# A change to a kernel

A Trainium2 kernel in Tile for eight cores. Each change is traced through the code before it is run; then its result is given, and at the end why.

## The inputs

From the reference program:

~~~python
D_MODEL = 1024
BATCH = 1
SEQ = 1024
DEPTH = 2
N_A_LAYERS = DEPTH // 2
N_B_LAYERS = DEPTH - N_A_LAYERS
CONV_WIDTH = 31
N_HEADS = 8
HEAD_DIM = D_MODEL // N_HEADS // 2
V_DIM = 2 * HEAD_DIM
QK_WIDTH = N_HEADS * 2 * HEAD_DIM
V_WIDTH = N_HEADS * V_DIM
D_FF = -(-(8 * D_MODEL) // (3 * 256)) * 256
Q_BLOCK = 128
EPS = 1e-6
kernel_name = "yoco_conformer_diffattn_alibi"
_drawn_inputs = setup_float32
def setup_float32(seed: int = 0) -> dict:
    key = jax.random.key(0)
    ks = iter(jax.random.split(key, 32))
    f32 = jnp.float32
    def nrm(shape, scale):
        return jax.random.normal(next(ks), shape, f32) * scale
    def gain(shape):
        return 1.0 + nrm(shape, 0.02)
    D = D_MODEL
    return {
        "x": nrm((BATCH, SEQ, D), 1.0),
        "conv_norm_g": gain((N_A_LAYERS, D)),
        "pw1_w": nrm((N_A_LAYERS, D, 2 * D), D ** -0.5),
        "pw1_b": nrm((N_A_LAYERS, 2 * D), 0.02),
        "dw_w": nrm((N_A_LAYERS, CONV_WIDTH, D), CONV_WIDTH ** -0.5),
        "dw_b": nrm((N_A_LAYERS, D), 0.02),
        "conv_ln_g": gain((N_A_LAYERS, D)),
        "conv_ln_b": nrm((N_A_LAYERS, D), 0.02),
        "pw2_w": nrm((N_A_LAYERS, D, D), D ** -0.5),
        "pw2_b": nrm((N_A_LAYERS, D), 0.02),
        "kv_norm_g": gain((D,)),
        "w_k": nrm((D, QK_WIDTH), D ** -0.5),
        "w_v": nrm((D, V_WIDTH), D ** -0.5),
        "attn_norm_g": gain((N_B_LAYERS, D)),
        "w_q": nrm((N_B_LAYERS, D, QK_WIDTH), D ** -0.5),
        "lambda_q1": nrm((N_B_LAYERS, HEAD_DIM), 0.1),
        "lambda_k1": nrm((N_B_LAYERS, HEAD_DIM), 0.1),
        "lambda_q2": nrm((N_B_LAYERS, HEAD_DIM), 0.1),
        "lambda_k2": nrm((N_B_LAYERS, HEAD_DIM), 0.1),
        "subln_g": gain((N_B_LAYERS, V_DIM)),
        "w_o": nrm((N_B_LAYERS, V_WIDTH, D), V_WIDTH ** -0.5),
        "ffn_norm_g": gain((DEPTH, D)),
        "ffn_w1": nrm((DEPTH, D, D_FF), D ** -0.5),
        "ffn_w3": nrm((DEPTH, D, D_FF), D ** -0.5),
        "ffn_w2": nrm((DEPTH, D_FF, D), D_FF ** -0.5),
        "final_norm_g": gain((D,)),
    }
def setup_float32(seed=0):
    import zlib
    import numpy as np
    out = dict(_drawn_inputs(seed))
    spreads = {}
    factors = {'conv_norm_g': 3.462,
     'pw1_b': 2.898,
     'conv_ln_g': 2.968,
     'conv_ln_b': 3.198,
     'kv_norm_g': 4.477,
     'attn_norm_g': 6.401,
     'lambda_k2': 4.003,
     'subln_g': 6.205,
     'ffn_norm_g': 2.88,
     'final_norm_g': 2.812}
    for name, (base, spread) in spreads.items():
        noise = np.random.default_rng([zlib.crc32(name.encode()), seed]).standard_normal(out[name].shape)
        drawn = base * np.exp(spread * noise) if base else spread * noise
        out[name] = __import__('jax').numpy.asarray(drawn.astype(out[name].dtype))
    for name, factor in factors.items():
        out[name] = (out[name] * factor).astype(out[name].dtype)
    return out
def setup_inputs():
    return {k: jnp.asarray(v).astype(jnp.bfloat16) for k, v in setup_float32(0).items()}
~~~

## The kernel

This version passes the check below.

~~~python
import math
from contextlib import ExitStack
import ml_dtypes
import numpy as np
from concourse import bass, mybir
from concourse.libnrt import PhysicalAddress, get_dma_mask_from_physical
from concourse.replica_groups import logical_to_physical_core_id
BF = mybir.dt.bfloat16
F32 = mybir.dt.float32
HF = mybir.dt.float16
ACT = mybir.ActivationFunctionType
ALU = mybir.AluOpType
POOL = mybir.EngineType.Pool
CHIP = [list(range(8))]
D = 1024
KB = 8
T = 128
HALO = 30
TH = T + HALO
UX = T + 28
FFH = 1408
NFB = 11
EPS = 1e-6
LAMBDA_INIT = 0.8 - 0.6 * math.exp(-0.3)
NEG = -1.0e30
def input_shard_spec():
    return {
        "ffn_w1": (None, None, "hbm"),
        "ffn_w3": (None, None, "hbm"),
        "ffn_w2": (None, "hbm", None),
    }
def _percore():
    t = np.zeros((8, 128, 12), np.float32)
    for c in range(8):
        sl = 2.0 ** (-(c + 1.0))
        t[c, :, 0] = 0.0 if c < 1 else 1.0
        t[c, :, 9] = -sl
    return t
def _dist():
    p = np.arange(128, dtype=np.float32)[:, None]
    y = np.arange(1024, dtype=np.float32)[None, :]
    d = y - 896 - p
    return np.where(d <= 0, d, NEG).astype(np.float32)
def _consts():
    c = np.zeros((128, 288), np.float32)
    c[:, 0:128] = np.eye(128)
    for j in range(4):
        c[32 * j : 32 * j + 32, 128:160] = np.eye(32)
    c[:, 160:288] = 1.0
    return c.astype(ml_dtypes.bfloat16)
def kernel(tc, ins, outs):
    nc = tc.nc
    percore = nc.inline_tensor(_percore(), name="percore_tab")
    dist_t = nc.inline_tensor(_dist(), name="dist_tab")
    const_t = nc.inline_tensor(_consts(), name="const_tab")
    with (
        tc.sbuf_pool(name="sb", bufs=1) as sb,
        tc.sbuf_pool(name="wp", bufs=18) as wp,
        tc.sbuf_pool(name="wk", bufs=2) as wk,
        tc.psum_pool(name="pbig", bufs=2) as pbig,
        tc.psum_pool(name="ptp", bufs=4) as ptp,
        ExitStack() as es,
    ):
        ctr = [0]
        def uid():
            ctr[0] += 1
            return ctr[0]
        def big():
            return pbig.tile([128, 2, 512], F32, tag="big", name=f"big{uid()}")
        def bank():
            return ptp.tile([128, 512], F32, tag="tp", name=f"b{uid()}")
        def tpt(shape, dt=HF):
            return ptp.tile(shape, dt, tag="tp", name=f"tp{uid()}")
        def small(n=1):
            return wk.tile([128, n], F32, tag=f"sm{n}", bufs=8, name=f"sm{uid()}")
        recv_x = [sb.tile([128, KB + 1, T], HF, name=f"recv_x{i}") for i in range(2)]
        recv_p = [sb.tile([128, D], HF, name=f"recv_p{i}") for i in range(2)]
        recv_q = sb.tile([128, 8, T], HF, name="recv_q")
        recv_k = sb.tile([128, 8, T], HF, name="recv_k")
        recv_v = sb.tile([128, 8, T], HF, name="recv_v")
        recv_o = sb.tile([128, 8, T], HF, name="recv_o")
        recv_out = sb.tile([128, 4, 8, 256], BF, name="recv_out")
        cc = es.enter_context(
            tc.collective(
                replica_groups=CHIP,
                shared_outs=[t[:] for t in (*recv_x, *recv_p, recv_q, recv_k, recv_v, recv_o, recv_out)],
                sems=12,
            )
        )
        sems = cc.sems
        es.enter_context(tc.manual_schedule())
        sy = nc.sync
        cb = sb.tile([128, 288], BF, name="cb")
        nc.scalar.dma_start(out=cb[:, 0:160], in_=const_t[:, 0:160])
        nc.scalar.preload_act_table(ACT.Silu)
        def wt():
            return wp.tile([128, 2048], BF, tag="w", name=f"w{uid()}")
        def wload(src, after=None):
            t = wt()
            n = src.shape[1] * src.shape[2]
            v = t[:, :n].rearrange("p (k n) -> p k n", k=src.shape[1])
            ld = sy.dma_start(out=v, in_=src)
            if after is not None:
                tc.add_manual_dep(
                    ld.ins, after.ins.name, mybir.DependencyInfo(mybir.DependencyClass.Sync, mybir.DependencyReason.DATA), reason="keep the exchange clear"
                )
            return v
        wrm = sb.tile([128, 512], BF, name="wrm")
        nc.vector.memset(wrm[:], 0.0)
        pw1 = ins["pw1_w"][0].rearrange("(k p) n -> p k n", p=128)
        w_gate0 = wt().rearrange("p (k n) -> p k n", k=KB)
        sy.dma_start(out=w_gate0[:, 0:4, :], in_=pw1[:, 0:4, 1024:1280])
        pid = sy.partition_id()
        xin = ins["x"][0].rearrange("(c p) n -> c p n", p=T)
        xb = sb.tile([128, D], BF, tag="xb", name="xb")
        xh = sb.tile([HALO, D], BF, tag="part", name="xh")
        sy.dma_start(out=xb[:], in_=xin[bass.ds(pid, 1)].rearrange("o p n -> (o p) n"))
        sy.dma_start(out=xh[:], in_=xin[bass.ds((pid + 7) % 8, 1), T - HALO :, :].rearrange("o p n -> (o p) n"))
        ident = cb[:, 0:128]
        istk = cb[:, 128:160]
        ones = cb[:, 160:288]
        dwq = sb.tile([8, 4 * D], BF, tag="shC", name="dwq")
        dwv = dwq[:].rearrange("q (g j c) -> q g j c", g=32, j=4)
        dw = ins["dw_w"][0]
        va = sb.tile([24, 128], BF, name="va")
        rows = sb.tile([1, 2048], BF, tag="shR", name="rows")
        nc.vector.memset(dwv[:, :, 3, :], 0.0)
        nc.gpsimd.dma_start(out=va[0:8, :], in_=ins["conv_norm_g"][0].rearrange("(k p) -> k p", p=128))
        nc.gpsimd.dma_start(out=va[8:24, :], in_=ins["pw1_b"][0].rearrange("(k p) -> k p", p=128))
        for j in range(4):
            n = 8 if j < 3 else 7
            nc.scalar.dma_start(out=dwv[:n, :, j, :], in_=dw[j : j + 4 * (n - 1) + 1 : 4, :].rearrange("q (g c) -> q g c", c=32))
        ident16 = sb.tile([128, 128], HF, name="ident16")
        nc.vector.tensor_copy(ident16[:], ident)
        id32 = sb.tile([128, 128], HF, name="id32")
        nc.vector.tensor_scalar(id32[:], ident, 32.0, None, op0=ALU.mult)
        ones16 = sb.tile([128, 128], HF, name="ones16")
        nc.gpsimd.memset(ones16[:], 1.0)
        hmask = sb.tile([128, TH], HF, name="hmask")
        nc.gpsimd.memset(hmask[:], 1.0)
        uh = sb.tile([128, 8, 160], HF, tag="shU", name="uh")
        nc.gpsimd.memset(uh[:, :, TH:], 0.0)
        mhalf = sb.tile([128, 1], F32, name="mhalf")
        nc.gpsimd.memset(mhalf[:], -0.5)
        vecs = sb.tile([128, 128], BF, name="vecs")
        nc.gpsimd.memset(vecs[:], 0.0)
        sy.dma_start(out=w_gate0[:, 4:8, :], in_=pw1[:, 4:8, 1024:1280])
        w_pw1 = []
        for c in range(4):
            pair = [w_gate0] if c == 0 else [wload(pw1[:, :, 1024 + 256 * c : 1280 + 256 * c])]
            w_pw1.append(pair + [wload(pw1[:, :, 256 * c : 256 * c + 256])])
            if c == 0:
                pc = sb.tile([128, 12], F32, name="pc")
                sy.dma_start(out=pc[:], in_=percore[bass.ds(pid, 1), :, :].rearrange("o p f -> (o p) f"))
        nc.gpsimd.dma_start(out=rows[:, 0:1024], in_=ins["dw_b"][0:1, :])
        nc.gpsimd.dma_start(out=cb[:, 160:], in_=const_t[:, 160:])
        vsrc = [
            (ins["conv_ln_g"][0], 8),
            (ins["conv_ln_b"][0], 8),
            (ins["ffn_norm_g"][0], 8),
            (ins["ffn_norm_g"][1], 8),
            (ins["kv_norm_g"], 8),
            (ins["attn_norm_g"][0], 8),
            (ins["subln_g"][0], 1),
        ]
        off, r0 = [], 0
        for ap, n in vsrc:
            off.append(r0)
            r0 += n
        LG, LB, FG0, FG1, KVG, AG, SG = off
        def rows_w(ap, after=None):
            return [wload(ap[:, 2 * c : min(ap.shape[1], 2 * c + 2), :], after) for c in range((ap.shape[1] + 1) // 2)]
        def cols_w(ap, lo, hi, after=None):
            return [wload(ap[:, 4 * kh : 4 * kh + 4, lo:hi], after) for kh in range(2)]
        for (ap, n), r0 in zip(vsrc, off):
            sy.dma_start(out=vecs[r0 : r0 + n, :], in_=ap.rearrange("(k p) -> k p", p=128))
        sy.dma_start(out=rows[:, 1024:2048], in_=ins["pw2_b"][0:1, :])
        dist = sb.tile([128, D], F32, name="dist")
        sy.dma_start(out=dist[:], in_=dist_t[:, :])
        w_pw2 = rows_w(ins["pw2_w"][0].rearrange("(k p) n -> p k n", p=128))
        def ffn_up_w(l, c, after=None):
            lo, hi = 512 * c, min(FFH, 512 * c + 512)
            return [cols_w(ins[nm][l].rearrange("(k p) n -> p k n", p=128), lo, hi, after) for nm in ("ffn_w1", "ffn_w3")]
        up0 = [ffn_up_w(0, c) for c in range(3)]
        lamv = sb.tile([128, 4, 64], BF, name="lamv")
        for i, nm in enumerate(("lambda_q1", "lambda_k1", "lambda_q2", "lambda_k2")):
            sy.dma_start(out=lamv[:, i, :], in_=ins[nm][0:1, :].broadcast_to([128, 64]))
        fgb = sb.tile([128, D], BF, name="fgb")
        wqkv = {}
        def load_mid(after):
            dn = rows_w(ins["ffn_w2"][0].rearrange("(k p) n -> p k n", p=128), after)
            sy.dma_start(out=fgb[:], in_=ins["final_norm_g"][None, :].broadcast_to([128, D]))
            for nm in ("w_q", "w_k"):
                load_qkv(nm)
            return (dn,)
        def load_qkv(nm, after=None):
            src = (ins[nm][0] if nm == "w_q" else ins[nm]).rearrange("(k p) n -> p k n", p=128)
            wqkv[nm] = [cols_w(src, 512 * c, 512 * c + 512, after) for c in range(2)]
        w_o = []
        def load_late(after):
            load_qkv("w_v", after)
            w_o.extend(rows_w(ins["w_o"][0].rearrange("(k p) n -> p k n", p=128)))
        CG = [(0, 512), (512, 768), (768, 1024)]
        def sq(acc, src, eng, init=0.0):
            n = src.shape[1]
            junk = wk.tile([128, 512], HF, tag="junk" + eng, name=f"junk{uid()}")
            jv = junk[: src.shape[0], :n]
            if eng == "a":
                nc.scalar.activation(jv, src, ACT.Square, accum_out=acc)
            else:
                nc.vector.tensor_tensor_reduce(jv, src, src, 1.0, init, ALU.mult, ALU.add, acc)
        def inv_sqrt(total, np_=128):
            rs = small()
            nc.gpsimd.tensor_tensor(rs[:np_, :], total[:np_, :], mhalf[:np_, :], op=ALU.pow)
            return rs
        def diag(rs, np_=128):
            dg = wk.tile([128, 128], HF, tag="dg", name=f"dg{uid()}")
            nc.vector.tensor_scalar(dg[:np_, :np_], id32[:np_, :np_], rs[:np_, :], None, op0=ALU.mult)
            return dg
        def norm_T1(src, rs):
            dg = diag(rs)
            parts = [(0, 4, big()[:, 0, :]), (4, 7, big()[:, 0, :]), (7, 8, bank()[:])]
            res = []
            for k0, k1, t in parts:
                v = t.rearrange("p (k t) -> p k t", t=128)
                for k in range(k0, k1):
                    nc.tensor.matmul(v[:, k - k0, :], src[:, 128 * k : 128 * k + 128], dg[:], start=True, stop=True)
                res.append((k0, k1, v[:, : k1 - k0, :]))
            return res
        def bcol(ap, n):
            return ap.unsqueeze(2).broadcast_to([128, ap.shape[1], n])
        def bmid(ap, n):
            return ap.unsqueeze(1).broadcast_to([128, n, ap.shape[1]])
        def warm(n, w=None):
            ps = tpt([128, 512], F32)
            for _ in range(n):
                nc.tensor.matmul(ps[:], wrm[:, 0:128] if w is None else w, wrm[:], start=True, stop=True)
        warm(9)
        vpa = tpt([128, 24], BF)
        nc.tensor.transpose(vpa[:], va[:], ident[0:24, 0:24])
        xa_, xb_, xt_, ha_, hb_, ht_ = (small() for _ in range(6))
        sq(xb_[:], xb[:, 512:1024], "v", EPS * D)
        ca = sb.tile([128, 24], F32, name="ca")
        nc.vector.tensor_copy(ca[:], vpa[:])
        hb = sb.tile([128, 8], F32, name="hb")
        nc.vector.tensor_scalar(hb[:], ca[:, 16:24], 0.5, None, op0=ALU.mult)
        xnT = sb.tile([128, KB, TH], HF, tag="shX", name="xnT")
        tA, tB, tH = big(), big(), bank()
        for i, t in enumerate((tA, tB)):
            for k in range(4 * i, 4 * i + 4):
                nc.tensor.matmul(t[:, 0, 128 * (k % 4) : 128 * (k % 4) + 128], xb[:, 128 * k : 128 * k + 128], ident, start=True, stop=True)
        for k in range(8):
            nc.tensor.matmul(tH[:, HALO * k : HALO * k + HALO], xh[:, 128 * k : 128 * k + 128], ident[:HALO, :HALO], start=True, stop=True)
        warm(2)
        sq(xa_[:], xb[:, 0:512], "a")
        nc.vector.tensor_tensor(xnT[:, 0:4, HALO:], tA[:, 0, :].rearrange("p (k t) -> p k t", t=128), bcol(ca[:, 0:4], 128), op=ALU.mult)
        for k in range(4, 8):
            nc.scalar.activation(xnT[:, k, HALO:], tB[:, 0, 128 * (k % 4) : 128 * (k % 4) + 128], ACT.Copy, scale=ca[:, k : k + 1])
        nc.vector.tensor_tensor(xnT[:, :, :HALO], tH[:, : 8 * HALO].rearrange("p (k t) -> p k t", t=HALO), bcol(ca[:, 0:8], HALO), op=ALU.mult)
        nc.gpsimd.tensor_tensor(xt_[:], xa_[:], xb_[:], op=ALU.add)
        rs_x = inv_sqrt(xt_)
        sq(ha_[:HALO, :], xh[:, 0:512], "a")
        sq(hb_[:HALO, :], xh[:, 512:1024], "v", EPS * D)
        nc.gpsimd.tensor_tensor(ht_[:HALO, :], ha_[:HALO, :], hb_[:HALO, :], op=ALU.add)
        rs_h = inv_sqrt(ht_, HALO)
        wr = sb.tile([128, 32, 8], BF, name="wr")
        def wr_rows():
            for g in range(32):
                nc.tensor.matmul(wr_ps[:, g, :], dwq[:, 128 * g : 128 * g + 128], ident[0:8, 0:8], start=True, stop=True)
            nc.vector.tensor_scalar(wr[:], wr_ps, 0.5, None, op0=ALU.mult)
        dg_x = diag(rs_x)
        dg_h = diag(rs_h, HALO)
        rx_ps = tA[:, 1, :]
        wr_ps = tB[:, 1, 0:256].rearrange("p (g q) -> p g q", q=8)
        RX = sb.tile([128, TH], HF, name="RX")
        def rx_rows():
            nc.tensor.matmul(rx_ps[:, HALO:TH], ones16[:], dg_x[:], start=True, stop=True)
            nc.tensor.matmul(rx_ps[:, :HALO], ones16[:HALO, :], dg_h[:HALO, :HALO], start=True, stop=True)
            nc.vector.tensor_copy(RX[:], rx_ps[:, :TH])
        wd = sb.tile([128, 32, 8, 32], HF, tag="shA", name="wd")
        def wd_part(eng, i):
            g0 = 4 * i
            eng.tensor_tensor(
                wd[:, g0 : g0 + 4].rearrange("p g q c -> p (g q) c"),
                wr[:, g0 : g0 + 4].rearrange("p g q -> p (g q)").unsqueeze(2).broadcast_to([128, 32, 32]),
                istk.unsqueeze(1).broadcast_to([128, 32, 32]),
                op=ALU.mult,
            )
        nc.gpsimd.tensor_scalar(hmask[:, :HALO], hmask[:, :HALO], pc[:, 0:1], None, op0=ALU.mult)
        u4 = sb.tile([128, 32, UX], HF, tag="shB", name="u4")
        cps, rps = big(), big()
        cn0 = sb.tile([128, 512], HF, name="cn0")
        def glu_mm(b, s_):
            ps = bank()
            w = w_pw1[b // 2][1 - s_]
            for k in range(KB):
                nc.tensor.matmul(ps[:, :TH], w[:, k, 128 * (b % 2) : 128 * (b % 2) + 128], xnT[:, k, :], start=(k == 0), stop=(k == KB - 1))
            return ps
        def glu_out(b, gate, val):
            gt = wk.tile([128, TH], HF, tag="gt", name=f"gt{b}")
            nc.vector.tensor_tensor(gt[:], gate[:, :TH], RX[:], op=ALU.mult)
            th = wk.tile([128, TH], HF, tag="th", name=f"th{b}")
            nc.scalar.activation(th[:], gt[:], ACT.Tanh, scale=0.5, bias=hb[:, b : b + 1])
            vt = wk.tile([128, TH], HF, tag="vt", name=f"vt{b}")
            nc.vector.tensor_tensor(vt[:], val[:, :TH], RX[:], op=ALU.mult)
            th1 = wk.tile([128, TH], HF, tag="th1", name=f"th1{b}")
            nc.vector.scalar_tensor_tensor(th1[:], th[:], 1.0, hmask[:], op0=ALU.add, op1=ALU.mult)
            nc.vector.scalar_tensor_tensor(uh[:, b, :TH], vt[:], ca[:, 8 + b : 9 + b], th1[:], op0=ALU.add, op1=ALU.mult)
        def replicate(b):
            if b == 6:
                rb = [bank(), bank()]
                dst = [t[:] for t in rb]
            else:
                dst = [rps[:, 0, :], rps[:, 1, :]]
            for rp in range(2):
                for r in range(2):
                    r32 = 32 * (2 * rp + r)
                    for j in range(4):
                        nc.tensor.matmul(
                            dst[rp][32 * j : 32 * j + 32, r * UX : r * UX + UX], ident16[:, r32 : r32 + 32], uh[:, b, j : j + UX], start=True, stop=True
                        )
            if b == 6:
                for rp in range(2):
                    (nc.scalar.copy if rp else nc.vector.tensor_copy)(
                        u4[:, 4 * b + 2 * rp : 4 * b + 2 * rp + 2, :].rearrange("p g x -> p (g x)"), dst[rp][:, 0 : 2 * UX]
                    )
                return
            nc.scalar.copy(
                u4[:, 4 * b : 4 * b + 4, :].rearrange("p (a g) x -> p a (g x)", a=2), rps[:, :, 0 : 2 * UX]
            )
        c67 = []
        def conv(b):
            if b == 6:
                c67.append(bank())
            o = c67[0][:, 0:256] if b >= 6 else cps[:, b // 4, : 512 if b < 4 else 256]
            lo = 0 if b < 4 else 4 if b < 6 else 6
            last = {0: 3, 4: 5, 6: 7}[lo]
            if b == lo:
                nc.tensor.matmul(o, ones[0:1, :], rows[:, 128 * lo : 128 * last + 128], start=True, stop=False)
            for g in range(4 * b, 4 * b + 4):
                c = 32 * (g - 4 * lo)
                for q in range(8):
                    nc.tensor.matmul(o[:, c : c + 32], u4[:, g, 4 * q : 4 * q + T], wd[:, g, q, :], start=False, stop=(b == last and g % 4 == 3 and q == 7))
        st = wk.tile([128, 4, 6], F32, tag="st", name="st")
        g0 = glu_mm(0, 1)
        g1 = glu_mm(1, 1)
        v0 = glu_mm(0, 0)
        rx_rows()
        glu_out(0, g0, v0)
        v1 = glu_mm(1, 0)
        wr_rows()
        for i in range(8):
            wd_part(nc.gpsimd, i)
        bias = dist
        nc.gpsimd.tensor_scalar(bias[:], dist[:], pc[:, 9:10], None, op0=ALU.mult)
        glu_out(1, g1, v1)
        g2 = glu_mm(2, 1)
        g3 = glu_mm(3, 1)
        replicate(0)
        glu_out(2, g2, glu_mm(2, 0))
        replicate(1)
        glu_out(3, g3, glu_mm(3, 0))
        conv(0)
        for b in range(4, 8):
            gate = glu_mm(b, 1)
            glu_out(b, gate, glu_mm(b, 0))
            replicate(b - 2)
            conv(b - 3)
            if b == 6:
                for i in range(2):
                    nc.vector.bn_stats(st[:, i, :], cps[:, 0, 256 * i : 256 * i + 256])
                nc.scalar.copy(cn0[:], cps[:, 0, :])
        replicate(6)
        conv(5)
        replicate(7)
        conv(6)
        nc.vector.bn_stats(st[:, 2, :], cps[:, 1, 0:256])
        conv(7)
        vps = tpt([128, 128], BF)
        nc.tensor.transpose(vps[:], vecs[:], ident)
        warm(4)
        nc.vector.bn_stats(st[:, 3, :], c67[0][:, 0:256])
        mv = wk.tile([128, 2], F32, tag="mv", name="mv")
        nc.vector.bn_aggr(mv[:], st[:])
        lt, negmu = small(), small()
        nc.vector.tensor_scalar(lt[:], mv[:, 1:2], 1024.0, EPS * D, op0=ALU.mult, op1=ALU.add)
        nc.vector.tensor_scalar(negmu[:], mv[:, 0:1], -1.0, None, op0=ALU.mult)
        lrs = inv_sqrt(lt)
        cn = sb.tile([128, D], HF, tag="x16", name="cn")
        nc.scalar.activation(cn[:, 512:768], cps[:, 1, 0:256], ACT.Identity, bias=negmu[:])
        nc.scalar.activation(cn[:, 768:1024], c67[0][:, 0:256], ACT.Identity, bias=negmu[:])
        nc.vector.tensor_scalar(cn[:, 0:512], cn0[:], mv[:, 0:1], None, op0=ALU.subtract)
        cols = sb.tile([128, 128], F32, name="cols")
        nc.vector.tensor_copy(cols[:], vps[:])
        sg = sb.tile([128, 1], F32, name="sg")
        sT = sb.tile([128, KB, T], HF, tag="shY", name="sT")
        pw2_ps = [bank() for _ in range(3)]
        for p, (lo, hi) in zip(pw2_ps, CG):
            nc.tensor.matmul(p[:, : hi - lo], ones[0:1, :], rows[:, 1024 + lo : 1024 + hi], start=True, stop=False)
        for k0, k1, v in norm_T1(cn[:], lrs):
            for k in range(k0, k1):
                nc.scalar.activation(sT[:, k, :], v[:, k - k0, :], ACT.Silu, scale=cols[:, LG + k : LG + k + 1], bias=cols[:, LB + k : LB + k + 1])
        nc.vector.tensor_scalar(sg[:], cols[:, SG : SG + 1], 1.0 - LAMBDA_INIT, None, op0=ALU.mult)
        CGF = [(0, 512), (512, 896), (896, 1024)]
        def proj_rows(lhs_t, wts, ps=None, cg=CG):
            biased = ps is not None
            ps = ps or [bank() for _ in cg]
            flat = [w[:, kk, :] for w in wts for kk in range(w.shape[1])]
            for p, (lo, hi) in zip(ps, cg):
                for k, w in enumerate(flat):
                    nc.tensor.matmul(p[:, : hi - lo], lhs_t[:, k, :], w[:, lo:hi], start=(k == 0 and not biased), stop=(k == len(flat) - 1))
            return ps
        def proj_res(lhs_t, wts, base, xout, gsets, name, ps=None, hook=None):
            biased = ps is not None
            ps = ps or [bank() for _ in CG]
            flat = [w[:, kk, :] for w in wts for kk in range(w.shape[1])]
            nk = len(flat)
            x16 = sb.tile([128, D], HF, tag="x16", name=f"x16{name}")
            tA, tB = big(), big()
            parts = [(0, 4, tA[:, 0, :]), (4, 6, tB[:, 0, :]), (6, 8, tB[:, 1, :])]
            acc = [small() for _ in range(4)]
            def mm(g, k0, k1):
                lo, hi = CG[g]
                for k in range(k0, k1):
                    mmi = nc.tensor.matmul(ps[g][:, : hi - lo], lhs_t[:, k, :], flat[k][:, lo:hi], start=(k == 0 and not biased), stop=(k == nk - 1))
                    if hook is not None and (g, k) == (0, 5):
                        hook(mmi)
            def add(g):
                lo, hi = CG[g]
                nc.vector.tensor_tensor(x16[:, lo:hi], ps[g][:, : hi - lo], base[:, lo:hi], op=ALU.add)
            def rest(g):
                lo, hi = CG[g]
                nc.vector.tensor_tensor(xout[:, lo:hi], ps[g][:, : hi - lo], base[:, lo:hi], op=ALU.add)
            def tr(i):
                k0, k1, v = parts[i]
                for k in range(k0, k1):
                    nc.tensor.matmul(v[:, 128 * (k - k0) : 128 * (k - k0) + 128], x16[:, 128 * k : 128 * k + 128], ident16[:], start=True, stop=True)
            def ev(i, s, eng="v"):
                k0, k1, v = parts[i]
                gb, o = gsets[s]
                if eng == "v":
                    nc.vector.tensor_tensor(
                        o[:, k0:k1, :], v[:, : 128 * (k1 - k0)].rearrange("p (k t) -> p k t", t=128), bcol(cols[:, gb + k0 : gb + k1], 128), op=ALU.mult
                    )
                else:
                    for k in range(k0, k1):
                        nc.scalar.activation(o[:, k, :], v[:, 128 * (k - k0) : 128 * (k - k0) + 128], ACT.Copy, scale=cols[:, gb + k : gb + k + 1])
            if biased:
                mm(0, 0, 4)
                mm(1, 0, 4)
                mm(0, 4, nk)
            else:
                mm(0, 0, nk)
            add(0)
            sq(acc[0][:], x16[:, 0:512], "a")
            mm(1, 4 if biased else 0, nk)
            add(1)
            sq(acc[1][:], x16[:, 512:768], "a")
            tr(0)
            ev(0, 0)
            mm(2, 0, nk)
            add(2)
            tr(1)
            ev(1, 0, "a")
            sq(acc[2][:], x16[:, 768:1024], "a")
            rest(0)
            st = {}
            def mid():
                tr(2)
                ev(2, 0)
                nc.vector.tensor_scalar(acc[3][:], acc[0][:], acc[1][:], EPS * D, op0=ALU.add, op1=ALU.add)
                tot = small()
                nc.gpsimd.tensor_tensor(tot[:], acc[3][:], acc[2][:], op=ALU.add)
                st["rs"] = inv_sqrt(tot)
                if len(gsets) > 1:
                    ev(0, 1)
                st["dg"] = diag(st["rs"])
                rest(1)
                rest(2)
                if len(gsets) > 1:
                    ev(1, 1, "a")
                    ev(2, 1, "a")
            def rows_r(dst):
                nc.tensor.matmul(tA[:, 1, 0:128], ones16[:], st["dg"][:], start=True, stop=True)
                nc.vector.tensor_copy(dst, tA[:, 1, 0:128])
            return mid, rows_r, st
        def mm_cols(ps, wsel, xt, nb, mid=None, late=None):
            if mid is None:
                seq = [(b, k) for b in range(nb) for k in range(KB)]
            else:
                seq = [(b, k) for k0, k1 in ((0, 4), (4, 6), (6, 8)) for b in range(nb) for k in range(k0, k1)]
            for i, (b, k) in enumerate(seq):
                if mid is not None and i == 4 * nb:
                    mid()
                if late is not None and i == 16:
                    late()
                mmi = nc.tensor.matmul(
                    ps[:, 128 * b : 128 * b + 128], wsel[k // 4][:, k % 4, 128 * b : 128 * b + 128], xt[:, k, :],
                    start=(i == 0), stop=(i == len(seq) - 1),
                )
            return mmi
        def pair_send(dst, src, sem):
            for arm in tc.SwitchCoreId([POOL], n=128):
                peer = arm.logical ^ 1
                pd = logical_to_physical_core_id(peer, 0, trn_type="TRN2")
                pa = PhysicalAddress.from_phys(pd)
                cc.remote_dma(
                    dst, src, remote_sem=sem, pid=pa.pnc, routing_id=arm.pa.rid,
                    dma_engine_mask=get_dma_mask_from_physical(arm.pa.phys, pd),
                )
            cc.wait_inc(sem, 16, acquire=[dst])
        def ffn(l, lhs, wts, base, xres, up, dn, rx, rp, s0, s1, hook=None, ps=None):
            mine = sb.tile([128, KB + 1, T], HF, name=f"xfT{l}")
            mid, rows_r, _ = proj_res(lhs, wts, base, xres, [(FG0 if l == 0 else FG1, mine)], f"f{l}", ps)
            hts = [sb.tile([128, NFB, T], HF, tag=f"ht{w}", name=f"ht{l}_{w}") for w in range(2)]
            for who, c in ((0, 0), (0, 1), (1, 0), (1, 1), (0, 2), (1, 2)):
                xt, ht = (mine, rx)[who], hts[who]
                nb = min(4, NFB - 4 * c)
                n = 128 * nb
                first = (who, c) == (0, 0)
                pg = bank()
                mm_cols(pg, up[c][0], xt, nb, mid if first else None)
                R = bmid(xt[:, KB, :], nb)
                pv = bank()
                mmi = mm_cols(pv, up[c][1], xt, nb, late=(lambda: rows_r(mine[:, KB, :])) if first else None)
                if first:
                    pair_send(rx[:], mine[:], s0)
                if dn is None and (who == 1 or l == 0):
                    dn = hook(mmi)
                gs = wk.tile([128, 512], F32, tag="gs", bufs=1, name=f"gs{l}_{who}_{c}")
                nc.vector.tensor_tensor(gs[:, :n].rearrange("p (b t) -> p b t", t=T), pg[:, :n].rearrange("p (b t) -> p b t", t=T), R, op=ALU.mult)
                sl = wk.tile([128, 512], HF, tag="sl", name=f"sl{l}_{who}_{c}")
                nc.scalar.activation(sl[:, :n], gs[:, :n], ACT.Silu)
                sr = wk.tile([128, 512], F32, tag="sr", bufs=1, name=f"sr{l}_{who}_{c}")
                nc.vector.tensor_tensor(sr[:, :n].rearrange("p (b t) -> p b t", t=T), sl[:, :n].rearrange("p (b t) -> p b t", t=T), R, op=ALU.mult)
                nc.vector.tensor_tensor(ht[:, 4 * c : 4 * c + nb, :].rearrange("p b t -> p (b t)"), sr[:, :n], pv[:, :n], op=ALU.mult)
            ps = proj_rows(hts[1], dn[0])
            part = sb.tile([128, D], HF, tag="part", name=f"part{l}")
            for p, (lo, hi) in zip(ps, CG):
                (nc.vector.tensor_copy if lo else nc.scalar.copy)(part[:, lo:hi], p[:, : hi - lo])
            pair_send(rp[:], part[:], s1)
            nc.vector.tensor_tensor(xres[:], xres[:], rp[:], op=ALU.add)
            return hts[0], dn
        negm = sb.tile([128, 8, 2], F32, name="negm")
        ls = sb.tile([128, 8, 2], F32, name="ls")
        lsum = sb.tile([128, 2], F32, name="lsum")
        lexp = sb.tile([128, 2], F32, name="lexp")
        nlam = sb.tile([128, 1], F32, name="nlam")
        attA = sb.tile([128, 3072], HF, tag="shC", name="attA")
        qk_s = attA[:, 0:2048].rearrange("p (w s f) -> p w s f", w=2, s=8)
        v_s = attA[:, 2048:3072].rearrange("p (s f) -> p s f", s=8)
        attB = sb.tile([128, 2048], HF, tag="shB", name="attB")
        o_s, oT = (attB[:, 1024 * i : 1024 * i + 1024].rearrange("p (s f) -> p s f", s=8) for i in range(2))
        x1 = sb.tile([128, D], F32, tag="xa", name="x1")
        h0, dn0 = ffn(0, sT, w_pw2, xb, x1, up0, None, recv_x[0], recv_p[0], sems[0], sems[1], hook=load_mid, ps=pw2_ps)
        (dn0,) = dn0
        x2 = sb.tile([128, D], F32, tag="xc", name="x2")
        xq = sb.tile([128, KB, T], HF, tag="shX", name="xq")
        xkv = sb.tile([128, KB, T], HF, tag="shU", name="xkv")
        mid, rows_r, st_q = proj_res(h0, dn0, x1, x2, [(AG, xq), (KVG, xkv)], "q", hook=load_late)
        RQ = sb.tile([128, T], HF, name="RQ")
        for c in range(2):
            junk = wk.tile([128, 512], HF, tag="junkv", name=f"ljunk{c}")
            nc.vector.tensor_tensor_reduce(
                junk[:, :64], lamv[:, 2 * c, :], lamv[:, 2 * c + 1, :], 1.0, 0.0, ALU.mult, ALU.add, lsum[:, c : c + 1]
            )
        for s, (nm, xt) in enumerate((("w_q", xq), ("w_k", xkv))):
            pair = [bank(), bank()]
            for hh in range(2):
                mm_cols(
                    pair[hh], wqkv[nm][hh], xt, 4, mid if s == 0 and hh == 0 else None, (lambda: rows_r(RQ[:])) if s == 0 and hh == 1 else None
                )
                if s == 0 and hh == 0:
                    continue
                for h2 in ((0, 1) if s == 0 else (hh,)):
                    nc.vector.scalar_tensor_tensor(
                        qk_s[:, s, 4 * h2 : 4 * h2 + 4, :], pair[h2][:].rearrange("p (b t) -> p b t", b=4), -0.125 if s == 0 else 1.0, bmid(RQ[:], 4),
                        op0=ALU.mult, op1=ALU.mult,
                    )
            rv = (recv_q, recv_k)[s]
            inc = cc.remote_dma_broadcast_einops(rv[:], qk_s[:, s], remote_sem=sems[(2, 9)[s]], rearrange="R p S f -> S p R f")
            cc.wait_inc(sems[(2, 9)[s]], inc, acquire=[rv[:]])
        rv32 = small()
        nc.gpsimd.tensor_scalar(rv32[:], st_q["rs"][:], 32.0, None, op0=ALU.mult)
        nc.scalar.preload_act_table(ACT.Exp)
        up1 = []
        v_ps = [bank(), bank()]
        def v_mm(hh, k0, k1):
            for k in range(k0, k1):
                nc.tensor.matmul(v_ps[hh][:], xkv[:, k, :], wqkv["w_v"][hh][k // 4][:, k % 4, :], start=(k == 0), stop=(k == KB - 1))
            if k1 == KB:
                nc.scalar.activation(v_s[:, 4 * hh : 4 * hh + 4, :].rearrange("p b t -> p (b t)"), v_ps[hh][:], ACT.Copy, scale=rv32[:])
        v_mm(0, 0, KB)
        nc.scalar.activation(lexp[:], lsum[:], ACT.Exp)
        att = sb.tile([128, 12288], HF, tag="shA", name="att")
        xs_t = [att[:, 2048 * j : 2048 * j + 2048].bitcast(F32) for j in range(3)]
        p_t = [att[:, 6144 + 2048 * j : 8192 + 2048 * j].rearrange("p (c n) -> p c n", c=2) for j in range(2)]
        pT_t = [att[:, 10240 + 1024 * j : 11264 + 1024 * j] for j in range(2)]
        oss = sb.tile([128, 8], F32, name="oss")
        ors = sb.tile([128, 8], F32, name="ors")
        rl = sb.tile([128, 8, 2], F32, name="rl")
        s_ps = [big(), big()]
        qorder = [2, 5, 6, 4, 7, 3, 1, 0]
        vec_copy = {(7, 1), (0, 0), (7, 0), (6, 0), (4, 1)}
        rank_of = {i: m for m, i in enumerate(qorder)}
        z_ps, a_ps = {}, {}
        def S(i, c):
            flat = s_ps[c][:].rearrange("p a b -> p (a b)")
            for kb0 in range(0, i + 1, 4):
                kb1 = min(i + 1, kb0 + 4)
                mmi = nc.tensor.matmul(
                    flat[:, 128 * kb0 : 128 * kb1], recv_q[64 * c : 64 * c + 64, i, :], recv_k[64 * c : 64 * c + 64, kb0:kb1, :], start=True, stop=True
                )
                if not up1:
                    up1.append(ffn_up_w(1, 0, mmi))
        def xs(i, c):
            return xs_t[(2 * rank_of[i] + c) % 3][:, : 128 * (i + 1)]
        def X(i, c):
            n, y0 = 128 * (i + 1), 896 - 128 * i
            flat = s_ps[c][:].rearrange("p a b -> p (a b)")
            nc.vector.tensor_tensor_reduce(xs(i, c), flat[:, :n], bias[:, y0 : y0 + n], 1.0, -NEG, ALU.add, ALU.min, negm[:, i, c : c + 1])
        def P(i):
            return p_t[rank_of[i] % 2]
        def E(i, c):
            nc.scalar.activation(
                P(i)[:, c, : 128 * (i + 1)], xs(i, c), ACT.Exp, scale=-1.0, bias=negm[:, i, c : c + 1], accum_out=ls[:, i, c : c + 1]
            )
        dgs = {}
        def R(i):
            if not dgs:
                nc.vector.tensor_scalar(nlam[:], lexp[:, 1:2], lexp[:, 0:1], -LAMBDA_INIT, op0=ALU.subtract, op1=ALU.add)
                nc.vector.tensor_scalar(idl[:], ident16[:], nlam[:], None, op0=ALU.mult)
            nc.vector.reciprocal(rl[:, i, :], ls[:, i, :])
            dgs[i] = wk.tile([128, 128], HF, tag="dg", name=f"dg{uid()}")
            nc.vector.scalar_tensor_tensor(
                dgs[i][:], idl[:], ls[:, i, 0:1], rl[:, i, 1:2].broadcast_to([128, 128]), op0=ALU.mult, op1=ALU.mult
            )
        def Z(i, h):
            z = z_ps[i, h] = bank()
            for kb in range(4 * h, min(i + 1, 4 * h + 4)):
                for c, mul in enumerate((ident16, dgs[i])):
                    nc.tensor.matmul(
                        z[:, 128 * (kb % 4) : 128 * (kb % 4) + 128], P(i)[:, c, 128 * kb : 128 * kb + 128], mul[:], start=(c == 0), stop=(c == 1)
                    )
        def pT(i):
            return pT_t[rank_of[i] % 2]
        def G(i, h):
            lo, n = 512 * h, 128 * min(4, i + 1 - 4 * h)
            (nc.vector.tensor_copy if (i, h) in vec_copy else nc.scalar.copy)(pT(i)[:, lo : lo + n], z_ps[i, h][:, :n])
        def A(i):
            a_ps[i] = tpt([128, 128], F32)
            for kb in range(i + 1):
                mmi = nc.tensor.matmul(a_ps[i][:], pT(i)[:, 128 * kb : 128 * kb + 128], recv_v[:, kb, :], start=(kb == 0), stop=(kb == i))
            if len(up1) == 1:
                up1.append(ffn_up_w(1, 1, mmi))
        def W(i):
            junk = wk.tile([128, 512], HF, tag="junka", name=f"junk{uid()}")
            nc.scalar.activation(junk[:, :128], a_ps[i][:], ACT.Square, scale=rl[:, i, 0:1], accum_out=oss[:, i : i + 1])
        def N(i):
            t = small()
            nc.gpsimd.tensor_scalar(t[:], oss[:, i : i + 1], 1.0 / 128, EPS, op0=ALU.mult, op1=ALU.add)
            nc.gpsimd.tensor_tensor(ors[:, i : i + 1], t[:], mhalf[:], op=ALU.pow)
        def O(i):
            nc.vector.tensor_scalar(o_s[:, i, :], a_ps[i][:], ors[:, i : i + 1], rl[:, i, 0:1], op0=ALU.mult, op1=ALU.mult)
        def send_v():
            inc = cc.remote_dma_broadcast_einops(recv_v[:], v_s, remote_sem=sems[3], rearrange="R p S f -> S p R f")
            cc.wait_inc(sems[3], inc, acquire=[recv_v[:]])
        idl = sb.tile([128, 128], F32, tag="x16", name="idl")
        order = """S2a S2b X2a F1 X2b S5a E2a S5b X5a F2 E2b F3 X5b E5a S6a R2 S6b E5b X6a Z20 F4 G20 X6b S4a
        E6a R5 S4b E6b X4a Z50 X4b Z51 G50 S7a VC R6 E4a S7b X7a A2 G51 Z60 E4b X7b Z61 S3a W2 E7a
        N2 R4 S3b A5 G60 E7b X3a Z40 X3b G61 S1a O2 W5 S1b R7 Z41 G40 N5 A6 G41 E3a X1a Z70 O5
        E3b G70 A4 Z71 W6 R3 W4 N6 E1a X1b Z30 G71 E1b S0a N4 S0b O6 G30 X0a A7 X0b R1 E0a O4
        W7 Z10 E0b A3 N7 W3 R0 G10 N3 O7 Z00 A1 G00 W1 O3 N1 A0 W0 N0 O1 O0"""
        steps = {"S": S, "X": X, "E": E, "R": R, "Z": Z, "G": G, "A": A, "W": W, "N": N, "O": O}
        for tok in order.split():
            f, a = tok[0], tok[1:]
            if f == "F":
                v_mm(1, 2 * int(a) - 2, 2 * int(a))
                if a == "4":
                    send_v()
            elif f in "SXE":
                steps[f](int(a[0]), "ab".index(a[1]))
            elif f in "ZG":
                steps[f](int(a[0]), int(a[1]))
            elif f != "V":
                steps[f](int(a))
        inc = cc.remote_dma_broadcast_einops(recv_o[:], o_s, remote_sem=sems[4], rearrange="R p S f -> S p R f")
        cc.wait_inc(sems[4], inc, acquire=[recv_o[:]])
        warm(6)
        warm(5, o_s[:, qorder[-1], :])
        nc.scalar.preload_act_table(ACT.Silu)
        for h in range(4):
            tp = bank()[:, 0 : 2 * T] if h % 2 == 0 else big()[:, 0, 0 : 2 * T]
            for k in range(2):
                tr = nc.tensor.matmul(tp[:, T * k : T * k + T], recv_o[:, 2 * h + k, :], ident16[:], start=True, stop=True)
                if len(up1) == 2:
                    up1.append(ffn_up_w(1, 2, tr))
            dst = oT[:, 2 * h : 2 * h + 2, :].rearrange("p k t -> p (k t)")
            if h % 2:
                nc.scalar.activation(dst, tp, ACT.Copy, scale=sg[:])
            else:
                nc.vector.tensor_scalar(dst, tp, sg[:], None, op0=ALU.mult)
        x3 = sb.tile([128, D], F32, tag="xa", name="x3")
        dn_src = ins["ffn_w2"][1].rearrange("(k p) n -> p k n", p=128)
        h1, dn1 = ffn(
            1, oT, w_o, x2, x3, up1, None, recv_x[1], recv_p[1], sems[5], sems[6], hook=lambda i: (rows_w(dn_src, i),)
        )
        (dn1,) = dn1
        ps = proj_rows(h1, dn1, cg=CGF)
        x4 = sb.tile([128, D], F32, tag="xc", name="x4")
        y = sb.tile([128, D], BF, tag="shY", name="y")
        a, b, c, t = small(), small(), small(), small()
        xg = att[:, 0:2048].bitcast(F32)
        def gain(lo, hi):
            nc.vector.scalar_tensor_tensor(xg[:, lo:hi], x4[:, lo:hi], 32.0, fgb[:, lo:hi], op0=ALU.mult, op1=ALU.mult)
        for acc, p, (lo, hi) in zip((a, b, c), ps, CGF):
            nc.vector.tensor_tensor(x4[:, lo:hi], p[:, : hi - lo], x3[:, lo:hi], op=ALU.add)
            if acc is not c:
                sq(acc[:], x4[:, lo:hi], "a")
                gain(lo, hi)
        nc.vector.tensor_scalar(c[:], a[:], b[:], EPS * D, op0=ALU.add, op1=ALU.add)
        sq(t[:], x4[:, 896:1024], "v", c[:])
        rs = inv_sqrt(t)
        gain(896, 1024)
        for h in range(4):
            sl = slice(256 * h, 256 * h + 256)
            if h % 2:
                nc.scalar.activation(y[:, sl], xg[:, sl], ACT.Copy, scale=rs[:])
            else:
                nc.vector.tensor_scalar(y[:, sl], xg[:, sl], rs[:], None, op0=ALU.mult)
        osem = (sems[7], sems[8], sems[10], sems[11])
        outv = outs[0][0].rearrange("(r p) n -> p r n", p=128)
        for arm in tc.SwitchCoreId([POOL], n=512):
            lg = arm.logical
            pd = logical_to_physical_core_id(lg - lg % 8, arm.node_id_4, trn_type="TRN2")
            pa = PhysicalAddress.from_phys(pd)
            for h in range(4):
                cc.remote_dma(
                    recv_out[:, h, lg % 8, :], y[:, 256 * h : 256 * h + 256], remote_sem=osem[h], pid=pa.pnc, routing_id=arm.pa.rid,
                    dma_engine_mask=get_dma_mask_from_physical(arm.pa.phys, pd),
                )
        pg = nc.partition_id()
        with tc.If(pg == 0):
            for h in range(4):
                sl = slice(256 * h, 256 * h + 256)
                cc.wait_inc(osem[h], 96, acquire=[recv_out[:, h]])
                nc.sync.dma_start(out=outv[:, :, sl], in_=recv_out[:, h])
~~~

## The check

Each version is built for the chip and then run in the instruction-level simulator with its race detector on. The run must end, and the outputs must be finite and agree with the reference within bounds. A version can fail by a data race, a semaphore race, a deadlock, NaN or inf, wrong values, a read of memory that it has not written, or a refusal by the build. The simulator fills memory that was never written with NaN and refuses most reads of bytes that still belong to an earlier tile. Tile gives a tile its slot at its first write; tiles of one tag take their slots in the order in which the code first writes them, while other ready work may be reordered; a deadlock over slots is found when the kernel is built.

## Change 1, to the kernel above

~~~diff
--- before.py
+++ after.py
@@ -632,7 +632,7 @@
                 nc.vector.tensor_scalar(idl[:], ident16[:], nlam[:], None, op0=ALU.mult)
             nc.vector.reciprocal(rl[:, i, :], ls[:, i, :])
             dgs[i] = wk.tile([128, 128], HF, tag="dg", name=f"dg{uid()}")
-            nc.vector.scalar_tensor_tensor(
+            nc.gpsimd.scalar_tensor_tensor(
                 dgs[i][:], idl[:], ls[:, i, 0:1], rl[:, i, 1:2].broadcast_to([128, 128]), op0=ALU.mult, op1=ALU.mult
             )
         def Z(i, h):
~~~

### Trace

1. The diff has one hunk, inside `R(i)`. The instruction that fills `dgs[i]` moves from `nc.vector` to `nc.gpsimd`. It touches `dgs[i]` (tag `dg`, pool `wk`, two slots, [128,128] HF), `idl` (F32, tag `x16`), `ls[:, i, 0:1]` and a broadcast of `rl[:, i, 1:2]`. Shapes, ops, names and tags are unchanged, and no semaphore is named.

2. Memory legality: does any operand lie in PSUM? `idl`, `ls` and `rl` are made by `sb.tile`, and `dgs[i]` by `wk.tile`. All four are SBUF. The Trainium skill's PSUM page bars GpSimd from PSUM only, so this closes on the four allocation lines.

3. Instruction legality: may GpSimd run a scalar-tensor-tensor with a pointer scalar and a step-0 second input? Printed Pool instructions include `nc.gpsimd.tensor_scalar(bias[:], dist[:], pc[:, 9:10], ...)`, a [128,1] pointer scalar, and `eng.tensor_tensor` in `wd_part`, with broadcast inputs and HF output. The fused form occurs in the printed code only on `nc.vector`. The Trainium skill does not say that the Pool form is accepted or barred. All operands start at partition 0 and all inputs are F32. This remains open as the main risk of a build refusal.

4. First trip, `R(2)`. Vector writes `nlam`, then `idl`, then `rl[:, 2, :]`; ScalarE wrote `ls[:, 2, :]` through `accum_out` in E2a and E2b. GpSimd now reads `idl` and `rl` across engines. Could it read early? The tiles are tracked, and Tile generates the semaphores from RAW dependencies, including under this manual order. The bytes read are column 2, both components of which the reciprocal has written. No stale read follows.

5. Consumer: `Z(2,0)` uses `dgs[2]` as the second `mul`. The matmul is a tracked reader, so its wait moves to GpSimd's completion. The token order is `R2 S6b E5b X6a Z20`, so the producer precedes the reader.

6. Slots of `dg`: `R` runs for 2, 5, 6, 4, 7, 3, 1, 0. `dgs[2]` and `dgs[5]` take two slots once the earlier diagonals are released. `R6` reuses the slot of 2; its last reader is Z20, which precedes it. For the middle trip, `R4` follows `Z50` and `Z51`, readers of 5. `R7` follows Z61, the last reader of 6. `R3` follows Z41; `R1` follows Z71; `R0` follows Z31 if it existed, but i=3 has only Z30, which also precedes it. No slot waits on a later instruction.

7. Pool queue: can `R` block behind something that needs it? `send_v` at F4 lies between R2 and R5. It needs `v_s`, hence `v_mm(1,...)` on TensorE and a ScalarE activation. TensorE reaches F4 after Z20, which needs R2, already ahead on Pool. If Pool waits there for peers' `sems[3]`, every peer issues its send before its own R5, so no circle of cores forms.

8. Later, `N2` sits before `R4`. N2 needs W2, which needs A2; A2 needs G20 and received `recv_v`, all before R4 in the code. `N5` precedes R3 and needs A5 from Z50/Z51 and R5. The last trip, R0, follows N7; N7 needs A7, from Z70, Z71 and R7. All edges point backwards in the list, so no deadlock appears.

9. Pool cores: the skill warns that a Pool instruction reading another core's partitions from the preceding one needs a wait. Here every operand and output is partition-aligned, so each core reads its own 16 partitions. `rl` and `idl` come from VectorE anyway.

10. Values: the result is `idl * ls0 * (1/ls1)`, HF on write, with the same op order. Ordinary GpSimd elementwise work computes in fp32, so rounding stays the same or close. A scale of `nlam*ls0/ls1` is no larger than before. No NaN or wrong-value path opens.

11. `idl` shares tag `x16` with `cn` and the `x16` tiles of `proj_res`. Its next claimant is `x16f1` in the second `ffn`; that first write must wait for R0's read, now on Pool, which is earlier in the code. `rl` column 2 is never rewritten. Closed.

12. Weighing: ordering, slots, values and memory rules close. The riskiest new access is GpSimd's read of `rl` and `idl` after VectorE's writes, closed by tracked dependencies on those tiles. The one unresolved matter is whether the Pool engine accepts this fused instruction; no rule against it is found. The forecast is a pass, with a build refusal as the chief alternative.

Verdict before the run: it passes the check (chance of passing: 64 in 100).

### Result

The version was refused by the build.

~~~text
ValueError: I-2132: Engine Pool is invalid for TensorScalarPtr instruction. Must be DVE. A scalar_tensor_tensor runs only on the Vector engine (DVE), and the compiler refuses the program. Use nc.vector.scalar_tensor_tensor
~~~

## Trying a fix

Step 3 left this refusal open. I-2132 names engine Pool and the moved `nc.gpsimd.scalar_tensor_tensor` in `R(i)`, the only such Pool call printed. The repair needs a form that Pool accepts: `rl[:, i, 1:2]` is one value per partition, so `nc.gpsimd.tensor_scalar` can take it as second scalar.

~~~diff
--- before.py
+++ after.py
@@ -633,6 +633,6 @@
             nc.vector.reciprocal(rl[:, i, :], ls[:, i, :])
             dgs[i] = wk.tile([128, 128], HF, tag="dg", name=f"dg{uid()}")
-            nc.gpsimd.scalar_tensor_tensor(
-                dgs[i][:], idl[:], ls[:, i, 0:1], rl[:, i, 1:2].broadcast_to([128, 128]), op0=ALU.mult, op1=ALU.mult
+            nc.gpsimd.tensor_scalar(
+                dgs[i][:], idl[:], ls[:, i, 0:1], rl[:, i, 1:2], op0=ALU.mult, op1=ALU.mult
             )
         def Z(i, h):
~~~

The product stays `idl * ls0 * (1/ls1)` in the same order, and both scalars are F32 [128,1] columns. Pool already runs `tensor_scalar` with one pointer scalar for `bias` and with two immediates in `N`; `O` shows two pointer scalars only on VectorE. That pairing on Pool is the remaining build risk. No tile or count is added, and the Pool waits follow the token order, so a pass is likely. Chance of passing: 88 in 100.

The patched version passed the check.

The run confirms that the build takes `nc.gpsimd.tensor_scalar` with two pointer scalars, `ls[:, i, 0:1]` and `rl[:, i, 1:2]`, for all eight trips of `R`, and that the outputs pass the check; the patched version was not run on a chip. The patch cures the fault. All eight diagonals stay on Pool, and no order is added. Only the `scalar_tensor_tensor` form is given up; both multiplications are still one instruction. No other printed place needs mending.

## Why change 1 failed

A `scalar_tensor_tensor` is a Vector-only operation. The rule comes from the build's message and turns on the engine and the operation, whatever memory the operands lie in. Before the change the same call was protected by `nc.vector`.

On a chip. The build refuses this version, so no program exists and nothing reaches a chip.

The trace in hindsight. Step 3 asked the deciding question and named the refusal, but left it open. Step 12 then turned "no rule against it is found" into a pass at 64. What was assumed is that Pool's `tensor_scalar` and `tensor_tensor` together imply the fused form.

The printed code gave evidence against that. Each printed `scalar_tensor_tensor`, in `glu_out`, the `qk_s` scaling, `gain` and the old `R`, is on `nc.vector`, while Pool's printed arithmetic is only `tensor_tensor` and `tensor_scalar`. That is a hint, not a proof. An operation that no printed line puts on that engine deserved lower odds than 64.

Step 7 also erred: it supposed that Pool might wait at `send_v` for `sems[3]`. `cc.wait_inc(sems[3], inc, acquire=[recv_v[:]])` executes nothing and holds no engine; later accesses of `recv_v` wait. Its conclusion that no circle of cores forms still stands. The slot order in step 6 and the order of Pool's instructions in step 8 hold on a recount, and the patched version passed with both unchanged.

To carry over. When a change moves an instruction to another engine, check that the engine accepts that exact operation, not just its operands' memory and its simpler relatives: `scalar_tensor_tensor` is Vector only, while a `tensor_scalar` with two per-partition scalars built here on GpSimd.
